# A change to a kernel

A Trainium2 kernel in raw Bass. Each change is traced through the code before it is run; then its result is given, and at the end why.

## The inputs

From the reference program:

~~~python
D_MODEL = 1024
BATCH = 1
SEQ = 1024
DEPTH = 2
N_MIXERS = 2
N_SB = (DEPTH + 1) // 2
N_MLA = DEPTH // 2
HEAD_DIM = 64
N_SB_HEADS = 12
N_MLA_HEADS = 12
MLA_Q_RANK = 768
MLA_KV_RANK = 256
MLA_NOPE = 64
MLA_ROPE = 32
MLA_QK = MLA_NOPE + MLA_ROPE
MLA_V = 64
N_MEM = 256
N_MEM_HEADS = 4
MEM_HEAD_DIM = 64
MEM_Q = N_MEM_HEADS * MEM_HEAD_DIM
MIX_WIDTH = N_SB_HEADS * HEAD_DIM + MEM_Q
SB_IN = 3 * N_SB_HEADS * HEAD_DIM + MEM_Q
MLA_IN = MLA_Q_RANK + MLA_KV_RANK + MLA_ROPE + MEM_Q
D_FF = -(-8 * D_MODEL // (3 * 256)) * 256
Q_BLOCK = 128
ROPE_THETA = 10000.0
EPS = 1e-6
kernel_name = "hybrid_stickbreak_mla_memory_swiglu"
_drawn_inputs = setup_inputs
def setup_inputs(seed: int = 0) -> dict:
    key = jax.random.key(seed)
    ks = iter(jax.random.split(key, 32))
    def w(shape, fan_in, extra=1.0):
        return jax.random.normal(next(ks), shape, jnp.float32) * (fan_in ** -0.5) * extra
    def gain(shape):
        return 1.0 + 0.05 * jax.random.normal(next(ks), shape, jnp.float32)
    res_scale = (2.0 * DEPTH) ** -0.5
    x = jax.random.normal(next(ks), (BATCH, SEQ, D_MODEL), jnp.float32)
    mem = jax.random.normal(next(ks), (BATCH, N_MEM, D_MODEL), jnp.float32)
    offset = jax.random.randint(next(ks), (BATCH, 1), 0, 1024, dtype=jnp.int32)
    positions = offset + jnp.arange(SEQ, dtype=jnp.int32)[None, :]
    return {
        "x": x,
        "mem": mem,
        "positions": positions,
        "ln_attn": gain((DEPTH, D_MODEL)),
        "w_out": w((DEPTH, MIX_WIDTH, D_MODEL), MIX_WIDTH, res_scale),
        "ln_mem": gain((DEPTH, D_MODEL)),
        "w_mem_kv": w((DEPTH, D_MODEL, 2 * MEM_Q), D_MODEL),
        "g_qn_mem": gain((DEPTH, MEM_HEAD_DIM)),
        "g_kn_mem": gain((DEPTH, MEM_HEAD_DIM)),
        "ln_ffn": gain((DEPTH, D_MODEL)),
        "w_ffn_gu": w((DEPTH, D_MODEL, 2 * D_FF), D_MODEL),
        "w_ffn_down": w((DEPTH, D_FF, D_MODEL), D_FF, res_scale),
        "sb_w_in": w((N_SB, D_MODEL, SB_IN), D_MODEL),
        "mla_w_in": w((N_MLA, D_MODEL, MLA_IN), D_MODEL),
        "mla_q_norm": gain((N_MLA, MLA_Q_RANK)),
        "mla_w_q_up": w((N_MLA, MLA_Q_RANK, N_MLA_HEADS * MLA_QK), MLA_Q_RANK),
        "mla_kv_norm": gain((N_MLA, MLA_KV_RANK)),
        "mla_w_kv_up": w((N_MLA, MLA_KV_RANK, N_MLA_HEADS * (MLA_NOPE + MLA_V)), MLA_KV_RANK),
        "mla_g_qn": gain((N_MLA, MLA_QK)),
        "mla_g_kn": gain((N_MLA, MLA_QK)),
    }
def setup_inputs(seed=0):
    import zlib
    import numpy as np
    out = dict(_drawn_inputs(seed))
    spreads = {}
    factors = {'ln_attn': 3.249,
     'ln_mem': 8.0,
     'g_qn_mem': 8.0,
     'g_kn_mem': 8.0,
     'mla_q_norm': 8.0,
     'mla_kv_norm': 8.0,
     'mla_g_qn': 8.0,
     'mla_g_kn': 8.0}
    for name, (base, spread) in spreads.items():
        noise = np.random.default_rng([zlib.crc32(name.encode()), seed]).standard_normal(out[name].shape)
        drawn = base * np.exp(spread * noise) if base else spread * noise
        out[name] = __import__('jax').numpy.asarray(drawn.astype(out[name].dtype))
    for name, factor in factors.items():
        out[name] = (out[name] * factor).astype(out[name].dtype)
    return out
~~~

## The kernel

This version passes the check below. Parts that the changes do not touch are left out, as marked.

~~~python
from contextlib import ExitStack
import concourse.bass as bass
import numpy as np
from concourse import mybir
P = 128
F32 = mybir.dt.float32
F32R = mybir.dt.float32r
I32 = mybir.dt.int32
ALU = mybir.AluOpType
ACT = mybir.ActivationFunctionType
AX = mybir.AxisListType.X
D = 1024
S = 1024
ND, NS = D // P, S // P
HALF = 512
DEPTH = 2
HD = 64
HEADS = 12
PAIRS = HEADS // 2
NOPE, ROPE = 64, 32
QK = NOPE + ROPE
Q_RANK, KV_RANK = 768, 256
MEM, MEM_HEADS = 256, 4
MEM_Q = MEM_HEADS * HD
FF = 2816
NF = FF // P
SB_Q = HEADS * HD
# ... lines 28 to 32 left out
CONST_AT = HT_AT + 2 * ND * S * 4
WORK_AT = CONST_AT + 5 * 1024
X_AT = 229344 - NS * D * 4
class Memory:
    def __init__(self, nc, at, end):
        self.nc, self.at, self.end = nc, at, end
    def __call__(self, name, shape, dtype=F32):
        size = int(np.prod(shape[1:])) * 4
        t = self.nc.alloc_sbuf_tensor_at(name, shape, dtype, offset=self.at)
        self.at += (size + 31) // 32 * 32
# ... lines 43 to 51 stand in the diff
    def __exit__(self, *exc):
        super().__exit__(*exc)
        if exc[0] is None:
            self.nc.clear_and_free_semaphores(self.semaphores)
            self.nc.all_engine_barrier()
# ... lines 57 to 62 left out
class Constants:
    def __init__(self, k, sem):
        self.k, self.t = k, [k["ident"], k["tmp_strict"], k["tmp_causal"], k["tmp_upper"], k["tmp_lower"]]
        self.filled, self.made, self.copied = sem("const_filled"), sem("const_made"), sem("const_copied")
# ... lines 67 to 74 left out
    def on_vector(self, dve):
# ... lines 76 to 79 left out
            if name == "strict":
                dve.tensor_copy(self.k[name][:, P:2 * P], self.t[n][:])
# ... lines 82 to 88 stand in the diff
    NH = ND // 2
    NU = NF
# ... lines 91 to 96 left out
    small = Memory(nc, WORK_AT + 104 * KB, WORK_AT + 104 * KB + 512)
# ... lines 98 to 153 left out
    QUARTERS = ((0, 0), (0, 1), (1, 0), (1, 1))
    LAST = NU - 1
# ... lines 156 to 162 stand in the diff
        (g_in, w_hi_done, w_lo_done, o_hi_done, o_lo_done, w_used, made, mixed, squared, root, inverse, normed, turned,
         b_raw_done, t1_made, t2_made, t3_made, t4_made, x_out) = (
# ... lines 165 to 171 left out
                             "hid_done"))
        left_out = {n: sem(f"left_out_{n}") for n in LEFT}
# ... lines 174 to 182 stand in the diff
        block = ctx.enter_context(nc.Block())
        def pairs(eng, step):
# ... lines 185 to 201 left out
        def wait_used(eng, g):
            p, i = divmod(g, NC)
            if i == NC - 1:
                eng.wait_ge(dn_made, 4 * (p + 1))
            else:
                eng.wait_ge(dn_used, (NC - 1) * p + i + 1)
        @block.sync
        def _(sp):
            def load_gu(i, b):
                sp.dma_start(raw[b][:], gu_rows[:, :, bass.ds(i * 2 * P + b * FF, 2 * P)]).then_inc(gu_in[b], 16)
            def keep(name, i):
                src = mixed_hid[name][:] if name in mixed_hid else hidden({"a11": 0, "a12": 2, "a22": 3, "s3": 1}[name])
                sp.dma_start(a_dram[bass.ds(i * P + LEFT.index(name) * NC * P, P), :], src).then_inc(left_out[name], 16)
# ... lines 215 to 232 left out
            def load_left(g):
                p, i = divmod(g, NC)
                name = DOWN[p][0]
                if g >= RING:
                    sp.wait_ge(a_lo_done, g - RING + 1)
# ... lines 238 to 244 left out
            def load_down(g):
                p, i = divmod(g, NC)
                load_left(g)
                if p < 3:
                    if g >= RING:
                        sp.wait_ge(wd_hi_done, g - RING + 1)
# ... lines 251 to 256 left out
            def store(r, c, p, n):
                rows, cols = quarter(r, c)
# ... lines 259 to 271 stand in the diff
            sp.dma_start(w_raw[0][:, HALF:D], w_out[0:P, HALF:D]).then_inc(w_in[2], 16)
            for c in range(1, ND):
                if c >= 2:
                    sp.wait_ge(w_lo_done, w_split(c - 2))
                sp.dma_start(w_raw[c % 2][:], w_out[c * P:(c + 1) * P, :]).then_inc(w_in[c % 2], 16)
# ... lines 277 to 279 left out
            for t in range(NS):
                sp.dma_start(x[:, t, :], x_dram[t * P:(t + 1) * P, :]).then_inc(x_in[t], 16)
            with nc.allow_non_contiguous_dma("gain"):
                sp.dma_start(gcol[:], gain_columns(gain)).then_inc(g_in, 16)
            def keep_x(t):
                sp.wait_ge(mixed, 2 * (t + 1))
                sp.dma_start(x_att[t * P:(t + 1) * P, :], x[:, t, :]).then_inc(x_out, 16)
# ... lines 287 to 304 left out
            for g in range(RING, NDOWN):
# ... lines 306 to 312 left out
                for m in range(4):
                    for (r, c), at in (((0, 0), 5 + 2 * m), ((0, 1), 23 + m), ((1, 1), 27 + m), ((1, 0), 33 + m)):
                        if g == at:
                            t, cols = 4 * r + m, quarter(r, c)[1]
                            sp.dma_start(x[:, t, cols], x_att[t * P:(t + 1) * P, cols]).then_inc(x_back[r, c], 16)
# ... lines 318 to 321 left out
                if early and g == 5 * NC + 6:
                    sp.wait_ge(summed["t4"], NC)
                    early.load(nc, sp)
                if early and g == 6 * NC + 1:
                    early.load_weights(nc, sp, 3)
                    early.load_gains(nc, sp)
            store(1, 1, 5, 2)
# ... lines 329 to 335 stand in the diff
                u = 2 * i + b
# ... lines 337 to 352 left out
            def shear(i, n, first):
# ... lines 354 to 360 left out
                if n >= 2:
                    pool.wait_ge(sheared, 4 * i + (1, 3)[n - 2])
                if name in mixed_hid:
                    pool.wait_ge(left_out[name], 16 * i + 16)
                pool.tensor_tensor(out, left, right, op).then_inc(sheared, 1)
# ... lines 366 to 404 left out
        def _(act):
# ... lines 406 to 478 left out
            for h, arrived in ((0, w_in[0]), (1, w_in[2])):
                cols = slice(h * HALF, (h + 1) * HALF)
# ... lines 481 to 776 left out
        def _(pe):
# ... lines 778 to 832 left out
            def mix_part(n, c, first, last):
                t, half = n // 2, n % 2
                cols, rows = slice(half * HALF, (half + 1) * HALF), slice(t % 4 * P, (t % 4 + 1) * P)
# ... lines 836 to 889 left out
                step(i, False, False)
# ... lines 891 to 896 stand in the diff
                 query_scale=None):
        self.nc, self.k, self.jobs, self.causal, self.ring = nc, k, jobs, causal, ring
        self.keys_of, self.blocks_of, self.scores, self.values, self.store = keys_of, blocks_of, scores, values, store
        self.p = [[rows_mem(f"{tag}_p{n}_{i}", [P, keys_of(4 * jobs[n][1] + i)]) for i in range(4)] for n in range(ring)]
# ... lines 901 to 906 left out
        self.o_tmp = mem(f"{tag}_o_tmp", [HD, HALF])
        self.o_out = [mem(f"{tag}_o_out{s}", [HD, HALF]) for s in range(2)]
# ... lines 909 to 911 left out
        (self.scores_made, self.raw_max, self.nmax_done, self.exp_done, self.inv_done, self.rows_done,
         self.turned, self.hi_done, self.split_done, self.pv_made, self.tmp_done, self.out_done) = (
# ... lines 914 to 920 stand in the diff
        if plan is None:
# ... lines 922 to 924 left out
        def score_up_to(count):
            nonlocal made
            while made < count:
                exp_up_to(made)
                row_up_to(made - 1)
                steps.append(("S", made // 4, made % 4))
# ... lines 931 to 1014 left out
    def act(self, act, steps, turn=0, extra=None):
        for kind, *step in steps:
            if kind == "P":
                n, i = step
                s, keys = 4 * n + i, self.keys_of(4 * self.jobs[n % self.nj][1] + i)
# ... lines 1020 to 1044 left out
    def dve(self, dve, steps, turn=0, extra=None, ready=None):
        for kind, *step in steps:
            if kind == "S":
                n, i = step
                s, keys = 4 * n + i, self.keys_of(4 * self.jobs[n % self.nj][1] + i)
# ... lines 1050 to 1080 left out
            elif kind == "E":
                n = step[0]
                dve.wait_ge(self.tmp_done, turn * self.nj + n + 1)
                dve.wait_ge(self.stored[n % 2], 16 + 16 * (turn * (self.nj // 2) + n // 2))
                dve.tensor_tensor(self.o_out[n % 2][:], self.o_ps[n % len(self.o_ps)][0:HD, :], self.o_tmp[:],
# ... lines 1086 to 1088 left out
    def begin(self, sp):
        for s in (self.pv_made, self.out_done):
            sp.sem_inc(s, 1)
        for s in self.stored:
            sp.sem_inc(s, 16)
    def sync(self, sp, turn=0):
# ... lines 1095 to 1103 stand in the diff
    return ap.unsqueeze(1).broadcast_to([P, n, w])
class MemoryTiles:
    PIECES = 4
    def __init__(self, nc, tag, raws):
        KB = 1024
        def place(name, at, shape, dtype=F32, base=WORK_AT):
            return Memory(nc, base + int(at * KB), 229344)(f"{tag}_{name}", shape, dtype)
        self.xn, self.junk = place("xn", 0, [P, 4, D]), place("junk", 16, [P, D])
        self.early_junk = place("early_junk", 100, [P, D])
        self.mem_x = place("mem_x", 22, [P, MEM // P, D], F32, HT_AT)
        self.raw = [place(f"raw{n}", at, [P, 2, 2 * MEM_Q], F32, base) for n, (base, at) in enumerate(raws)]
        self.wkv_hi = [place(f"wkv_hi{n}", at, [P, 2, 2 * MEM_Q], F32R) for n, at in enumerate((52, 56, 60, 72))]
        self.wkv_lo = [place(f"wkv_lo{n}", at, [P, 2, 2 * MEM_Q], F32R) for n, at in enumerate((76, 80, 84, 88))]
        self.wq_raw = place("wq_raw", 44, [P, ND, MEM_Q])
        self.wq_hi, self.wq_lo = place("wq_hi", 64, [P, ND, MEM_Q], F32R), place("wq_lo", 92, [P, ND, MEM_Q], F32R)
        small = Memory(nc, WORK_AT + 104 * KB, X_AT)
        self.ss, self.std, self.rstd = (small(f"{tag}_{n}", [P, NS]) for n in ("ss", "std", "rstd"))
        self.mss, self.mstd, self.mrstd = (small(f"{tag}_{n}", [P, MEM // P]) for n in ("mss", "mstd", "mrstd"))
        self.gcol, self.mcol = small(f"{tag}_gcol", [P, ND]), small(f"{tag}_mcol", [P, ND])
        self.small = small
class EarlyMemory:
    def __init__(self, tiles, mem_dram, w_kv, ln, ln_mem):
        self.m, self.mem_dram, self.ln, self.ln_mem = tiles, mem_dram, ln, ln_mem
        self.rows = w_kv.rearrange("(c p) n -> p c n", p=P)
    def enter(self, sem):
        self.m_in, self.w_in = [sem(f"em_in{t}") for t in range(2)], [sem(f"ew_in{n}") for n in range(4)]
# ... lines 1130 to 1163 left out
    def upper_weights(self, act, n):
        act.wait_ge(self.w_in[n], 16)
# ... lines 1166 to 1182 left out
        dve.wait_ge(self.root, 1)
        dve.reciprocal(self.m.rstd[:, 0:4], self.m.std[:, 0:4]).then_inc(self.inverse, 1)
# ... lines 1185 to 1191 stand in the diff
    NM = MEM // P
    NKH, NB, RING = NM * MEM_HEADS, MEM_Q // P, 3
# ... lines 1194 to 1197 left out
    k_hh = place("k_hh", 28, [P, MEM_HEADS, MEM], F32R)
    k_ll = place("k_ll", 32, [P, MEM_HEADS, MEM], F32R)
    v = place("v", 36, [P, NM, MEM_HEADS, 2 * HD], F32R)
# ... lines 1201 to 1212 left out
    with Phase(nc) as ctx:
        sem = lambda n: ctx.semaphore(f"{tag}_{n}")
        x_in = [sem(f"x_in{t}") for t in range(NS)] if x_dram is not None else None
        m_in, w_in, wq_in = [sem(f"m_in{t}") for t in range(NM)], [sem(f"w_in{n}") for n in range(4)], sem("wq_in")
# ... lines 1217 to 1226 left out
        constants = None if early else Constants(k, sem)
# ... lines 1228 to 1230 left out
        turns = [(a, t) for a in range(2) for t in range(NM)]
# ... lines 1232 to 1239 left out
        def _(sp):
            if not early:
                for t in range(NM):
                    sp.dma_start(mem_x[:, t, :], mem_dram[t * P:(t + 1) * P, :]).then_inc(m_in[t], 16)
                for t in range(4):
                    sp.dma_start(x[:, t, :], x_dram[t * P:(t + 1) * P, :]).then_inc(x_in[t], 16)
                for n in range(4):
                    sp.dma_start(m.raw[n][:], kv_rows[:, 2 * n:2 * n + 2, :]).then_inc(w_in[n], 16)
                with nc.allow_non_contiguous_dma("gains"):
                    sp.dma_start(m.mcol[:], gain_columns(ln_mem)).then_inc(col_in, 16)
                    sp.dma_start(m.gcol[:], gain_columns(ln)).then_inc(col_in, 16)
                for t in range(4, NS):
                    sp.dma_start(x[:, t, :], x_dram[t * P:(t + 1) * P, :]).then_inc(x_in[t], 16)
            sp.dma_start(m.wq_raw[:], q_rows).then_inc(wq_in, 16)
            sp.dma_start(gk[:], g_k.partition_broadcast(P)).then_inc(g_in, 16)
# ... lines 1255 to 1260 stand in the diff
                constants.on_pool(pool)
                for n in range(4):
# ... lines 1263 to 1422 left out
        def _(pe):
# ... lines 1424 to 1436 left out
            def project(u, c):
# ... lines 1438 to 1443 left out
                cols = slice(b * P, (b + 1) * P)
# ... lines 1445 to 1502 left out
    mem = Memory(nc, WORK_AT + 40 * KB, WORK_AT + 71 * KB)
    with Phase(nc) as ctx:
        jobs = [(h, half) for h in range(MEM_HEADS) for half in range(2)]
# ... lines 1506 to 1518 stand in the diff
        rq_of = lambda n: rq[:].rearrange("p (t h) -> p t h", h=MEM_HEADS)[:, 4 * jobs[n][1]:4 * jobs[n][1] + 4, jobs[n][0]]
        four_of = lambda ap: ap.rearrange("p (i m) -> p i m", m=MEM)
        block = ctx.enter_context(nc.Block())
        @block.sync
        def _(sp):
            ahead.load(sp)
            for n, (h, half) in enumerate(jobs):
                sp.wait_ge(out_done, n + 1)
                sp.dma_start(ot_dram[SB_Q + h * HD:SB_Q + (h + 1) * HD, half * HALF:(half + 1) * HALF],
# ... lines 1528 to 1535 stand in the diff
                for i in ahead.at.get(n, ()):
                    ahead.lower(pool, i)
                work.pool(pool, n)
# ... lines 1539 to 1611 left out
        def _(dve):
# ... lines 1613 to 1629 left out
            def out(n):
                dve.wait_ge(tmp_done, n + 1)
                if n >= 2:
                    dve.wait_ge(stored[n % 2], 16 * (n // 2))
                dve.tensor_tensor(o_out[n % 2][:], o_ps[0:HD, :], o_tmp[:], ALU.add).then_inc(out_done, 1)
# ... lines 1635 to 1637 left out
            for n in range(NJ):
                work.dve(dve, 2 * n)
                if n + 1 < NJ:
                    inverses(n + 1)
                if n + 2 < NJ:
                    maxima(n + 2)
                lower(n)
                work.dve(dve, 2 * n + 1)
# ... lines 1646 to 1651 stand in the diff
        self.count = len(sources)
    def enter(self, ctx, tag):
        self.loaded = [ctx.semaphore(f"{tag}_loaded{n}") for n in range(self.count)]
        self.hi_done, self.lo_done = ctx.semaphore(f"{tag}_hi_done"), ctx.semaphore(f"{tag}_lo_done")
# ... lines 1656 to 1667 left out
class StickTiles:
    def __init__(self, nc, tag):
        def place(name, at, shape, dtype=F32):
            return Memory(nc, WORK_AT + int(at * 1024), 229344)(f"{tag}_{name}", shape, dtype)
        self.stage = [place(f"{n}32", 4 * i, [P, S]) for i, n in enumerate("qkv")]
        self.q_st, self.k_hh = place("q_st", 12, [P, 2, S], F32R), place("k_hh", 20, [P, 2, S], F32R)
        self.k_ll, self.v = place("k_ll", 128, [P, 2, S], F32R), place("v", 71, [P, NS, 2, HD])
        self.raw = [place(f"raw{i}", 92 + 4 * i, [P, ND, P]) for i in range(3)]
        self.w_hi = [place(f"w_hi{i}", 104 + 4 * i, [P, ND, P], F32R) for i in range(3)]
        self.w_lo = [place(f"w_lo{i}", 116 + 4 * i, [P, ND, P], F32R) for i in range(3)]
    def stage_out(self, dve, what, half, bank):
        dst, cols = self.stage["qkv".index(what)], slice(half * HALF, (half + 1) * HALF)
# ... lines 1680 to 1682 left out
    def upper_half(self, dve, half, part):
        cols = slice(half * HALF, (half + 1) * HALF)
# ... lines 1685 to 1693 left out
    def upper_keys(self, act, half, part):
        cols, r = slice(half * HALF, (half + 1) * HALF), slice((part - 1) * HD, part * HD)
# ... lines 1696 to 1698 left out
    def lower_half(self, dve, half, part):
        cols = slice(half * HALF, (half + 1) * HALF)
# ... lines 1701 to 1709 left out
    def repeat_lower(self, dve, half, h):
        cols = slice(half * HALF, (half + 1) * HALF)
# ... lines 1712 to 1717 left out
class FirstPair:
    UNITS = [("q", 1), ("k", 1), ("v", 1), ("q", 0), ("k", 0), ("v", 0)]
    def __init__(self, tiles, ahead, ht, bank, sources):
        self.t, self.ahead, self.ht, self.bank, self.sources = tiles, ahead, ht, bank, sources
        self.pe_at = {3 + i: (i // 2, i % 2) for i in range(12)}
        self.dve_at = {4: [0], 6: [1], 7: ["h0"], 8: [2], 9: ["h1"], 10: [3], 11: ["h2"], 12: [4], 13: ["h3"], 14: [5]}
    def enter(self, ctx, tag):
        self.filled, self.emptied, self.split_hi, self.lowered, self.next_hi, self.next_lo = (
            ctx.semaphore(f"{tag}_{n}") for n in ("filled", "emptied", "split_hi", "lowered", "next_hi", "next_lo"))
# ... lines 1727 to 1746 left out
    def pe(self, pe, at):
        if at in self.pe_at:
# ... lines 1749 to 1752 left out
            i, cols = "qkv".index(what), slice(half * HALF, (half + 1) * HALF)
# ... lines 1754 to 1777 left out
class LatentKeys:
    def __init__(self, nc, tag, ahead, wk, ht, bank):
        KB = 1024
        self.ahead, self.wk, self.ht, self.bank, self.tag = ahead, wk, ht, bank, tag
        self.k32 = Memory(nc, WORK_AT + int(129.5 * KB), 229344)(f"{tag}_k32", [P, NS, KV_RANK])
        self.k_rope = Memory(nc, WORK_AT + 128 * KB, 229344)(f"{tag}_k_rope", [P, NS, ROPE])
        self.pe_at = {3: 0, 5: 1, 7: 2, 9: 3, 11: 4, 13: 5, 14: 6, 15: 7}
        self.dve_at = {4: (0,), 6: (1,), 8: (2,), 10: (3,), 12: (4,), 14: (5,), 15: (6, 7)}
    def enter(self, ctx, tag):
        self.made, self.copied = ctx.semaphore(f"{tag}_k_made"), ctx.semaphore(f"{tag}_k_copied")
# ... lines 1788 to 1795 left out
    def unit(self, pe, t):
# ... lines 1797 to 1799 left out
        for c in range(ND):
            if t == 0:
                pe.wait_ge(self.ahead.lo_done, c + 1)
            last = product3(pe, self.bank[:, 0:width], self.ht["hi"][:, c, r], self.ht["lo"][:, c, r],
# ... lines 1804 to 1806 left out
        if at in self.pe_at:
            self.unit(pe, self.pe_at[at])
    def dve(self, dve, at):
        for t in self.dve_at.get(at, ()):
# ... lines 1811 to 1817 stand in the diff
    raw, w_hi, w_lo = tiles.raw, tiles.w_hi, tiles.w_lo
    NA, NR, NW, NZ = 4, 6, 3, 6
    above = Memory(nc, WORK_AT + 136 * 1024, 229344)
# ... lines 1821 to 1825 left out
    o_out = [(mem if s else high)(f"{tag}_o_out{s}", [P, HALF]) for s in range(2)]
# ... lines 1827 to 1847 left out
    HEADS = heads_through[-1]
# ... lines 1849 to 1879 left out
    with Phase(nc) as ctx:
        sem = lambda n: ctx.semaphore(f"{tag}_{n}")
        w_in = [sem(f"w_in{i}") for i in range(3)]
        w_hi_done = [sem(f"w_hi_done{i}") for i in range(3)]
        w_lo_done = [sem(f"w_lo_done{i}") for i in range(3)]
        (filled, emptied, split_hi, split_done, scores_made, abs_done, exp_done, soft_done, sp_done, run_added,
         run_hi_done, run_split, sums_made, weight_done, pv_made, out_done, lowered, keys_hi) = (
# ... lines 1887 to 1893 stand in the diff
                eng.wait_ge(sem, n)
        def pairs(eng, step):
            for g in range(PAIRS - 1):
                for t in range(NB):
                    step(t, g, False)
            for t in range(NB + LAG_PV + 1):
                step(t, PAIRS - 1, True)
        def use_count(use, g):
            return UN * g + F0 + (0 if g == PAIRS - 1 else order.index(use))
        @block.sync
        def _(sp):
            def load(i, g):
                sp.dma_start(raw[i][:], rows[:, :, g * P + i * SB_Q:g * P + i * SB_Q + P]).then_inc(w_in[i], 16)
            def store(g):
                for n, c in enumerate((1, 0)):
                    sp.wait_ge(out_done, 2 * g + n + 1)
                    sp.dma_start(ot_dram[g * P:(g + 1) * P, c * HALF:(c + 1) * HALF], o_out[n][:]).then_inc(stored[n], 16)
            for done, count in ((filled, F0 - 1), (emptied, F0 - 1), (split_hi, 1), (lowered, 3), (split_done, 1), (keys_hi, 2)):
                sp.sem_inc(done, count)
            for i in range(3):
                sp.sem_inc(w_in[i], 32)
                sp.sem_inc(w_hi_done[i], 2 if i < 2 else 1)
                sp.sem_inc(w_lo_done[i], 2 if i < 2 else 1)
            for g in range(PAIRS):
                for i in range(3):
                    if g + 2 < PAIRS:
                        sp.wait_ge(w_lo_done[i], g + 2)
# ... lines 1921 to 1927 stand in the diff
                pool.wait_ge(w_hi_done[i], g + 1)
# ... lines 1929 to 1949 left out
        def _(act):
            def upper(i, g):
                act.wait_ge(w_in[i], 16 * (g + 1))
                act.activation(w_hi[i][:], raw[i][:], ACT.Copy).then_inc(w_hi_done[i], 1)
            def values(half):
                tiles.values(act, half, bank).then_inc(emptied, 1)
# ... lines 1956 to 2093 left out
        def _(pe):
            def project(what, half, chunks, g, bank=bank):
                i, cols = "qkv".index(what), slice(half * HALF, (half + 1) * HALF)
# ... lines 2097 to 2181 left out
                beside(t, g, last)
            turn(1)
# ... lines 2184 to 2189 stand in the diff
ROUND = 1.5 * 2.0**23
PI_IN = 3.1415925
def latent_weights(nc, tag):
    mem = Memory(nc, WORK_AT, WORK_AT + 27 * 1024)
# ... lines 2194 to 2200 stand in the diff
    pos_i, pos = over(f"{tag}_pos_i", [P, NS], I32), over(f"{tag}_pos", [P, NS])
    freq, gq, gk = over(f"{tag}_freq", [P, H]), over(f"{tag}_gq", [P, QK]), over(f"{tag}_gk", [P, ROPE])
# ... lines 2203 to 2212 left out
    turns = [(g, c) for g in range(2) for c in range(NK)]
    units = [(b, half) for b in range(NQ) for half in range(2)]
    columns = lambda half: slice(half * HALF, (half + 1) * HALF)
    with Phase(nc) as ctx:
        sem = lambda n: ctx.semaphore(f"{tag}_{n}")
# ... lines 2218 to 2226 left out
        def _(sp):
# ... lines 2228 to 2231 left out
            with nc.allow_non_contiguous_dma("gains and positions"):
                sp.dma_start(pos_i[:], positions.rearrange("b (t p) -> p (b t)", p=P)).then_inc(rope_in, 16)
                sp.dma_start(gcol[:, 0:NQ], gain_columns(q_gain)).then_inc(g_in, 16)
                sp.dma_start(gcol[:, NQ:], gain_columns(kv_gain)).then_inc(g_in, 16)
            sp.dma_start(gq[:], g_q.partition_broadcast(P)).then_inc(rope_in, 16)
            sp.dma_start(gk[:], g_k[NOPE:QK].partition_broadcast(P)).then_inc(rope_in, 16)
# ... lines 2238 to 2243 stand in the diff
                pool.wait_ge(wq_hi_done, b - 1)
                pool.tensor_tensor(wq_lo[b % 2][:], wq_raw[b % 2][:], as_f32(wq_hi[b % 2][:]), ALU.subtract).then_inc(wq_lo_done, 1)
# ... lines 2246 to 2256 left out
        def _(dve):
# ... lines 2258 to 2261 left out
            def lower_query(u):
                b, half = units[u]
                dve.wait_ge(q_hi, u + 1)
                dve.scalar_tensor_tensor(cq["lo"][:, b, columns(half)], psum[u % 4][:], gcol[:, b:b + 1],
                                         as_f32(cq["hi"][:, b, columns(half)]), ALU.mult, ALU.subtract).then_inc(q_lo, 1)
            def lower(n):
                g, c = turns[n]
                dve.wait_ge(hi_done, n + 1)
                dve.scalar_tensor_tensor(ckv["lo"][:, c, columns(g)], psum[6 + n % 2][:], gcol[:, NQ + c:NQ + c + 1],
                                         as_f32(ckv["hi"][:, c, columns(g)]), ALU.mult, ALU.subtract).then_inc(lo_done, 1)
# ... lines 2272 to 2403 left out
def latent_heads(nc, tag, k, w_q_up, w_kv_up, g_k, cq, ckv, table, k_rot, k_ss, q_eps, at, psum, ot_dram):
    mem = Memory(nc, at, 229344)
    low = Memory(nc, HT_AT, CONST_AT)
    NQ, NK = Q_RANK // P, KV_RANK // P
    G, HT, H = NS * 2, NS // 2, ROPE // 2
# ... lines 2409 to 2426 left out
    tiles = lambda n: slice(HT * n, HT * (n + 1))
# ... lines 2428 to 2443 left out
    with Phase(nc) as ctx:
        def scores(pe, h, tile, out):
            rows, keys = slice(tile * P, (tile + 1) * P), (tile + 1) * P
            for at_key in range(0, keys, HALF):
                cols = slice(at_key, min(at_key + HALF, keys))
# ... lines 2449 to 2451 left out
        at_ = Attend(nc, ctx, f"{tag}a", low, psum, k, halves,
# ... lines 2453 to 2456 left out
        sem = lambda n: ctx.semaphore(f"{tag}_{n}")
# ... lines 2458 to 2482 left out
        def _(sp):
# ... lines 2484 to 2498 left out
            with nc.allow_non_contiguous_dma("gains"):
                sp.dma_start(gcol[0:NOPE, 0:1], g_k[0:NOPE].unsqueeze(1)).then_inc(g_in, 16)
            load(1)
            with sp.Fori(0, PAIRS - 2) as g:
                load(g + 2)
                at_.sync(sp, g)
            for h in range(2):
                sp.wait_ge(wq_lo[h], PAIRS)
                load_queries(h, PAIRS - 1)
            sp.wait_ge(wk_lo, PAIRS)
# ... lines 2509 to 2515 stand in the diff
                pool.wait_ge(v_hi, n + 1)
# ... lines 2517 to 2659 left out
        def _(dve):
# ... lines 2661 to 2668 left out
            def prepare(dve, what, g):
# ... lines 2670 to 2702 left out
                elif kind == "kturn":
# ... lines 2704 to 2706 left out
                    cols = columns(half)
# ... lines 2708 to 2720 left out
        def _(pe):
# ... lines 2722 to 2801 left out
            at_.pe(pe, opening, 0, lambda pe, what, g: prepare(pe, what, 0), ready)
            for unit in FIRST_UNITS[-4:]:
                released(unit, 0)
            at_.pe(pe, at_.first_steps, 0, lambda pe, what, g: prepare(pe, what, g + 1), ready, values_ready)
# ... lines 2806 to 2811 stand in the diff
        psum = {b: banks[:, b, :] for b in range(8)}
        psum["pair"] = [banks[:, 2 * i:2 * i + 2, :].rearrange("p a b -> p (a b)") for i in range(2)]
        x_mid = nc.dram_tensor("x_mid", (S, D), F32, kind="Internal").ap()
        ot_dram = nc.dram_tensor("attention_out_t", (D, S), F32, kind="Internal").ap()
        x_att = nc.dram_tensor("x_att", (S, D), F32, kind="Internal").ap()
        a_dram = nc.dram_tensor("hidden_rows", (7 * FF // 2, HALF), F32, kind="Internal").ap()
        k, mem = {}, Memory(nc, CONST_AT, WORK_AT)
# ... lines 2819 to 2821 left out
        mem = Memory(nc, WORK_AT, X_AT)
        for n in ("strict", "causal", "upper", "lower"):
            k["tmp_" + n] = mem("tmp_" + n, [P, P])
        mem = Memory(nc, HT_AT, CONST_AT)
        ht = {h: mem(f"ht_{h}", [P, ND, S], F32R) for h in ("hi", "lo")}
# ... lines 2827 to 2832 stand in the diff
            w_in = (a["sb_w_in"] if layer == 0 else a["mla_w_in"])[0]
            q_mem_at = w_in.shape[1] - MEM_Q
            chunks = w_in.rearrange("(c p) n -> p c n", p=P)
            if layer == 0:
                tiles = StickTiles(nc, f"{tag}s")
                ahead = Ahead(*([t[:] for t in kind] for kind in (tiles.raw, tiles.w_hi, tiles.w_lo)),
                              [chunks[:, :, i * SB_Q:i * SB_Q + P] for i in range(3)], {0: [0], 1: [1], 2: [2]})
                work = FirstPair(tiles, ahead, ht, psum[7], [chunks[:, :, P + i * SB_Q:2 * P + i * SB_Q] for i in range(3)])
            else:
                weights = latent_weights(nc, f"{tag}i")
                place = lambda n, at, dt=F32: Memory(nc, WORK_AT + at * 1024, 229344)(f"{tag}i_{n}", [P, ND, P], dt)
                wq_ring = ([place(f"wq_raw{i}", 92 + 4 * i) for i in range(2)], [place(f"wq_hi{i}", 100 + 4 * i, F32R) for i in range(2)],
                           [place(f"wq_lo{i}", 108 + 4 * i, F32R) for i in range(2)])
                ahead = Ahead(*([t[:, c, :] for c in range(ND)] + [w[:] for w in ws] for t, ws in zip(weights, wq_ring)),
                              [chunks[:, c, Q_RANK:Q_RANK + KV_RANK + ROPE] for c in range(ND)] +
# ... lines 2848 to 2857 stand in the diff
                ckv = {h: mem(f"ckv_{h}", [P, KV_RANK // P, S], F32R) for h in ("hi", "lo")}
                k_rot = mem("k_rot", [P, NS, ROPE])
                k_ss, q_eps = mem("k_ss", [P, NS]), mem("q_eps", [P, NS])
# ... lines 2861 to 2874 stand in the diff
def kernel(**inputs):
# ... lines 2876 to 2889 left out
~~~

## The check

Each version is built for the chip and then run in the instruction-level simulator with its race detector on. The run must end, and the outputs must be finite and agree with the reference within bounds. A version can fail by a data race, a semaphore race, a deadlock, NaN or inf, wrong values, a read of memory that it has not written, or a refusal by the build. The simulator fills memory that was never written with NaN and refuses most reads of bytes that still belong to an earlier tile.

## Change 1, to the kernel above

~~~diff
--- before.py
+++ after.py
@@ -43,9 +43,9 @@
         assert self.at <= self.end, (name, self.at, self.end)
         return t
 class Phase(ExitStack):
-    def __init__(self, nc):
+    def __init__(self, nc, kept=()):
         super().__init__()
-        self.nc, self.semaphores = nc, []
+        self.nc, self.semaphores = nc, list(kept)
     def semaphore(self, name):
         self.semaphores.append(self.nc.alloc_semaphore(name))
         return self.semaphores[-1]
@@ -82,7 +82,7 @@
         last.then_inc(self.copied, 1)
 def gain_columns(gain):
     return gain.rearrange("(c p) -> p c", p=P)
-def project_and_swiglu(nc, tag, k, x, x_dram, x_att, a_dram, ot_dram, w_out, gain, w_gu, w_down, psum, store_to, early):
+def project_and_swiglu(nc, tag, k, x, x_dram, x_att, a_dram, ot_dram, w_out, gain, w_gu, w_down, psum, store_to, early, heads_stored, heads_count, kept):
     KB = 1024
     def place(name, at, shape, dtype=F32, base=WORK_AT, end=X_AT):
         return Memory(nc, base + int(at * KB), end)(f"{tag}_{name}", shape, dtype)
@@ -156,7 +156,8 @@
     def hidden(q):
         fq, h = QUARTERS[q]
         return hid[:, fq, h * HALF:(h + 1) * HALF]
-    with Phase(nc) as ctx:
+    x_stored = nc.alloc_semaphore(f"{tag}_x_stored")
+    with Phase(nc, () if early else kept + [x_stored]) as ctx:
         sem = lambda n: ctx.semaphore(f"{tag}_{n}")
         x_in = [sem(f"x_in{t}") for t in range(NS)]
         w_in, o_in = [sem(f"w_in{s}") for s in range(3)], [sem(f"o_in{s}") for s in range(6)]
@@ -174,9 +175,9 @@
         a_in = [sem(f"a_in{r}") for r in range(RING)]
         x_back = {(r, c): sem(f"x_back{r}{c}") for r in range(2) for c in range(2)}
         d_in = {n: [sem(f"{n}_in{r}") for r in range(RING)] for n in ("b11", "b21", "b22", "b12")}
-        sheared, a_hi_done, a_lo_done, wd_hi_done, wd_lo_done, dn_used, dn_made, d1_done, added, stored = (
+        sheared, a_hi_done, a_lo_done, wd_hi_done, wd_lo_done, dn_used, dn_made, d1_done, added = (
             sem(n) for n in ("sheared", "a_hi_done", "a_lo_done", "wd_hi_done", "wd_lo_done", "dn_used", "dn_made", "d1_done",
-                             "added", "stored"))
+                             "added"))
         summed = {n: sem(f"{n}_summed") for n in ("t1", "t2", "t3", "t4")}
         if early:
             early.enter(sem)
@@ -259,13 +260,16 @@
                 for m in range(4):
                     t = 4 * r + m
                     sp.wait_ge(added, nth_add[p, m, n])
-                    sp.dma_start(store_to[t * P:(t + 1) * P, cols], x[:, t, cols]).then_inc(stored, 16)
+                    sp.dma_start(store_to[t * P:(t + 1) * P, cols], x[:, t, cols]).then_inc(x_stored, 16)
             for name in ("s1", "s2", "s3", "s4"):
                 sp.sem_inc(left_out[name], 16)
             def load_rows(q):
                 r, c = divmod(q, ND)
                 if q >= 6:
                     sp.wait_ge(o_lo_done, q - 5)
+                if q == PAIRS - 1:
+                    for stored in heads_stored:
+                        sp.wait_ge(stored, heads_count)
                 sp.dma_start(o_raw[q % 6][:], ot_dram[c * P:(c + 1) * P, r * HALF:(r + 1) * HALF]).then_inc(o_in[q % 6], 16)
             sp.dma_start(w_raw[0][:, 0:HALF], w_out[0:P, 0:HALF]).then_inc(w_in[0], 16)
             load_rows(0)
@@ -329,7 +333,8 @@
             store(1, 0, 6, 0)
             if early:
                 early.loaded(sp)
-            sp.wait_ge(stored, 16 * 4 * 4)
+            else:
+                sp.wait_ge(x_stored, 16 * 4 * 4)
         @block.gpsimd
         def _(pool):
             def sums(i, b, first):
@@ -891,6 +896,7 @@
             step(NU // 2 - 1, False, True)
             for g in range(NDOWN):
                 down(g)
+    return x_stored
 class Attend:
     def __init__(self, nc, ctx, tag, mem, psum, k, jobs, keys_of, blocks_of, causal, scores, values, store,
                  rows_mem, ring, score_banks, out_banks=(6, 7), plan=None, extras={}, lag=1, wrap=False, low_mem=None,
@@ -914,7 +920,7 @@
             ctx.semaphore(f"{tag}_{n}") for n in (
                 "scores_made", "raw_max", "nmax_done", "exp_done", "inv_done", "rows_done", "turned",
                 "hi_done", "split_done", "pv_made", "tmp_done", "out_done"))
-        self.stored = [ctx.semaphore(f"{tag}_stored{s}") for s in range(2)]
+        self.stored = [nc.alloc_semaphore(f"{tag}_stored{s}") for s in range(2)]
         self.ns, self.nj = 4 * len(jobs), len(jobs)
         self.first = [sum(blocks_of(half) for _, half in jobs[:n]) for n in range(len(jobs) + 1)]
         self.nt = self.first[-1]
@@ -1095,9 +1101,8 @@
         for n, (h, half) in enumerate(self.jobs):
             sp.wait_ge(self.out_done, 1 + turn * self.nj + n + 1)
             sp.dma_start(self.store(h, half, turn), self.o_out[n % 2][:]).then_inc(self.stored[n % 2], 16)
-    def finish(self, sp, turns=1):
-        for s in range(2):
-            sp.wait_ge(self.stored[s], 16 + 16 * turns * (self.nj // 2))
+    def stores(self, turns):
+        return 16 + 16 * turns * (self.nj // 2)
 def wide(ap, n, w):
     return ap.unsqueeze(2).broadcast_to([P, n, w])
 def rows_of(ap, n, w):
@@ -1185,7 +1190,7 @@
     def normalise(self, act, t, x):
         act.wait_ge(self.inverse, 1)
         act.activation(self.m.xn[:, t, :], x[:, t, :], ACT.Copy, scale=self.m.rstd[:, t:t + 1]).then_inc(self.normed, 1)
-def memory_heads(nc, tag, k, m, early, x, x_dram, ln, mem_dram, ln_mem, w_kv, g_q, g_k, w_q, ht, psum, ot_dram, ahead, work):
+def memory_heads(nc, tag, k, m, early, x, x_dram, ln, mem_dram, ln_mem, w_kv, g_q, g_k, w_q, ht, psum, ot_dram, ahead, work, x_stored):
     KB = 1024
     def place(name, at, shape, dtype=F32):
         return Memory(nc, WORK_AT + int(at * KB), X_AT)(f"{tag}_{name}", shape, dtype)
@@ -1255,6 +1260,8 @@
             with nc.allow_non_contiguous_dma("gains"):
                 for a in range(2):
                     sp.dma_start(gq[a * HD:(a + 1) * HD, 0:1], g_q.unsqueeze(1)).then_inc(g_in, 16)
+            if x_stored is not None:
+                sp.wait_ge(x_stored, 16 * 4 * 4)
         @block.gpsimd
         def _(pool):
             if not early:
@@ -1506,13 +1513,15 @@
         NJ, NP = len(jobs), 4
         p = [mem(f"{tag}a_p{s}", [P, 4, MEM]) for s in range(2)]
         pt_hi, pt_lo = [mem(f"{tag}a_pt_hi{s}", [P, HALF], F32R) for s in range(NP)], [mem(f"{tag}a_pt_lo{s}", [P, HALF], F32R) for s in range(NP)]
-        o_tmp, o_out = mem(f"{tag}a_o_tmp", [HD, HALF]), [mem(f"{tag}a_o_out{s}", [HD, HALF]) for s in range(2)]
+        o_tmp = mem(f"{tag}a_o_tmp", [HD, HALF])
+        top = Memory(nc, WORK_AT + (116 if early else 66) * KB, 229344)
+        o_out = [top(f"{tag}a_o_out{s}", [HD, HALF]) for s in range(2)]
         raw_nmx, nmx, rsum, rinv = ([mem(f"{tag}a_{n}{s}", [P, 4]) for s in range(2)] for n in ("raw_nmx", "nmx", "rsum", "rinv"))
         sem = lambda n: ctx.semaphore(f"{tag}a_{n}")
         scores_made, raw_max, nmax_done, exp_done, inv_done, rows_done, turned, hi_done, split_done, pv_made, tmp_done, out_done = (
             sem(n) for n in ("scores_made", "raw_max", "nmax_done", "exp_done", "inv_done", "rows_done", "turned", "hi_done",
                              "split_done", "pv_made", "tmp_done", "out_done"))
-        stored = [sem(f"stored{s}") for s in range(2)]
+        stored = [nc.alloc_semaphore(f"{tag}a_stored{s}") for s in range(2)]
         ahead.enter(ctx, f"{tag}n")
         work.enter(ctx, f"{tag}w")
         s_ps, t_ps, o_ps = psum["pair"], [psum[4], psum[5]], psum[6]
@@ -1528,8 +1537,6 @@
                              o_out[n % 2][:]).then_inc(stored[n % 2], 16)
                 work.sp(sp, n)
             work.arrived(sp)
-            for s in range(2):
-                sp.wait_ge(stored[s], 16 * (NJ // 2))
         @block.gpsimd
         def _(pool):
             for n in range(NJ):
@@ -1646,6 +1653,7 @@
                 if n:
                     out(n - 1)
             out(NJ - 1)
+    return stored
 class Ahead:
     def __init__(self, raw, hi, lo, sources, at):
         self.raw, self.hi, self.lo, self.sources, self.at = raw, hi, lo, sources, at
@@ -1811,7 +1819,7 @@
             dve.wait_ge(self.made, t + 1)
             dve.tensor_copy(self.k32[:, t, :], self.bank[:, 0:KV_RANK])
             dve.tensor_copy(self.k_rope[:, t, :], self.bank[:, KV_RANK:KV_RANK + ROPE]).then_inc(self.copied, 1)
-def stick_breaking(nc, tag, k, w_in_dram, ht, psum, ot_dram, tiles):
+def stick_breaking(nc, tag, k, w_in_dram, ht, psum, ot_dram, tiles, memory_stored):
     mem = Memory(nc, WORK_AT + 28 * 1024, WORK_AT + 71 * 1024)
     high = Memory(nc, WORK_AT + 75 * 1024, WORK_AT + 92 * 1024)
     q_st, k_hh, k_ll, v, stage = tiles.q_st, tiles.k_hh, tiles.k_ll, tiles.v, tiles.stage
@@ -1887,7 +1895,7 @@
             sem(n) for n in ("filled", "emptied", "split_hi", "split_done", "scores_made", "abs_done", "exp_done",
                              "soft_done", "sp_done", "run_added", "run_hi_done", "run_split", "sums_made",
                              "weight_done", "pv_made", "out_done", "lowered", "keys_hi"))
-        stored = [sem(f"stored{s}") for s in range(2)]
+        stored = [nc.alloc_semaphore(f"{tag}_stored{s}") for s in range(2)]
         block = ctx.enter_context(nc.Block())
         def wait(eng, sem, n):
             if n > 0:
@@ -1921,7 +1929,7 @@
                         load(i, g + 2)
                 store(g)
             for s in range(2):
-                sp.wait_ge(stored[s], 16 * PAIRS)
+                sp.wait_ge(memory_stored[s], 16 * MEM_HEADS)
         @block.gpsimd
         def _(pool):
             def lower(i, c, g):
@@ -2184,6 +2192,7 @@
             scores(0)
             scores(1)
             pairs(pe, step)
+    return stored
 TWO_PI = 6.283185307179586
 TURN = (6.28125, float(np.float32(np.int64(0.0019353071795864769 * 2**22) / 2.0**22)))
 TURN += (float(np.float32(TWO_PI - TURN[0] - TURN[1])),)
@@ -2194,7 +2203,7 @@
     width = KV_RANK + ROPE
     return (mem(f"{tag}_wk_raw", [P, ND, width]), mem(f"{tag}_wk_hi", [P, ND, width], F32R),
             mem(f"{tag}_wk_lo", [P, ND, width], F32R))
-def latent_inputs(nc, tag, k, w_dram, q_gain, kv_gain, positions, g_q, g_k, ht, cq, ckv, table, k_rot, k_ss, q_eps, at, psum, keys, ring):
+def latent_inputs(nc, tag, k, w_dram, q_gain, kv_gain, positions, g_q, g_k, ht, cq, ckv, table, k_rot, k_ss, q_eps, at, psum, keys, ring, memory_stored):
     H = ROPE // 2
     NQ, NK = Q_RANK // P, KV_RANK // P
     over = Memory(nc, at, WORK_AT + 92 * 1024)
@@ -2238,6 +2247,8 @@
             for b in range(4, NQ):
                 sp.wait_ge(wq_lo_done, b - 3)
                 load(b)
+            for s in range(2):
+                sp.wait_ge(memory_stored[s], 16 * MEM_HEADS)
         @block.gpsimd
         def _(pool):
             def lower_weights(b):
@@ -2509,7 +2520,6 @@
             load_keys(PAIRS - 1)
             for g in range(PAIRS - 2, PAIRS):
                 at_.sync(sp, g)
-            at_.finish(sp, PAIRS)
         @block.gpsimd
         def _(pool):
             def lower_values(h, n):
@@ -2806,6 +2816,7 @@
             with pe.Fori(1, PAIRS - 1) as g:
                 at_.pe(pe, at_.steps, g, lambda pe, what, g: prepare(pe, what, g + 1), ready, values_ready)
             at_.pe(pe, at_.closing, PAIRS - 1, None, ready, values_ready)
+    return at_.stored, at_.stores(PAIRS)
 def build(nc, a, out):
     with ExitStack() as ctx:
         banks = ctx.enter_context(nc.psum_tensor("banks", [P, 8, HALF], F32))
@@ -2827,6 +2838,7 @@
         x = Memory(nc, X_AT, 229344)("x", [P, NS, D])
         memory = [MemoryTiles(nc, f"l{layer}m", [(base, at) for at in places]) for layer, (base, places) in
                   enumerate(((WORK_AT, (92, 96, 64, 68)), (HT_AT, (30, 34, 38, 30))))]
+        kept, x_stored = [], None
         for layer in range(DEPTH):
             tag = f"l{layer}"
             x_dram = a["x"].rearrange("b s d -> (b s) d") if layer == 0 else x_mid
@@ -2848,10 +2860,10 @@
                               [chunks[:, :, b * P:(b + 1) * P] for b in range(2)],
                               {0: range(4), 1: range(4, 8), 3: [8], 5: [9]})
                 work = LatentKeys(nc, f"{tag}i", ahead, weights, ht, psum[7])
-            memory_heads(nc, f"{tag}m", k, memory[layer], layer > 0, x, x_dram if layer == 0 else None, a["ln_attn"][layer], a["mem"][0], a["ln_mem"][layer], a["w_mem_kv"][layer], a["g_qn_mem"][layer],
-                         a["g_kn_mem"][layer], w_in[:, q_mem_at:], ht, psum, ot_dram, ahead, work)
+            memory_stored = memory_heads(nc, f"{tag}m", k, memory[layer], layer > 0, x, x_dram if layer == 0 else None, a["ln_attn"][layer], a["mem"][0], a["ln_mem"][layer], a["w_mem_kv"][layer], a["g_qn_mem"][layer],
+                         a["g_kn_mem"][layer], w_in[:, q_mem_at:], ht, psum, ot_dram, ahead, work, x_stored)
             if layer == 0:
-                stick_breaking(nc, f"{tag}s", k, w_in, ht, psum, ot_dram, tiles)
+                heads_stored, heads_count = stick_breaking(nc, f"{tag}s", k, w_in, ht, psum, ot_dram, tiles, memory_stored), 16 * PAIRS
             else:
                 mem = Memory(nc, WORK_AT, 229344)
                 cq = {h: mem(f"cq_{h}", [P, Q_RANK // P, S], F32R) for h in ("hi", "lo")}
@@ -2861,14 +2873,16 @@
                 table = mem("rope_table", [P, S])
                 latent_inputs(nc, f"{tag}i", k, w_in[:, 0:q_mem_at], a["mla_q_norm"][0], a["mla_kv_norm"][0],
                               a["positions"], a["mla_g_qn"][0], a["mla_g_kn"][0], ht, cq, ckv, table, k_rot,
-                              k_ss, q_eps, mem.at, psum, work, wq_ring)
-                latent_heads(nc, f"{tag}a", k, a["mla_w_q_up"][0], a["mla_w_kv_up"][0], a["mla_g_kn"][0],
+                              k_ss, q_eps, mem.at, psum, work, wq_ring, memory_stored)
+                heads_stored, heads_count = latent_heads(nc, f"{tag}a", k, a["mla_w_q_up"][0], a["mla_w_kv_up"][0], a["mla_g_kn"][0],
                              cq, ckv, table, k_rot, k_ss, q_eps, mem.at, psum, ot_dram)
-            project_and_swiglu(nc, f"{tag}f", k, x, x_dram, x_att, a_dram, ot_dram, a["w_out"][layer], a["ln_ffn"][layer],
+            kept += memory_stored + heads_stored
+            x_stored = project_and_swiglu(nc, f"{tag}f", k, x, x_dram, x_att, a_dram, ot_dram, a["w_out"][layer], a["ln_ffn"][layer],
                                a["w_ffn_gu"][layer], a["w_ffn_down"][layer], psum,
                                x_mid if layer == 0 else out.rearrange("b s d -> (b s) d"),
                                EarlyMemory(memory[1], a["mem"][0], a["w_mem_kv"][1], a["ln_attn"][1], a["ln_mem"][1])
-                               if layer == 0 else None)
+                               if layer == 0 else None, heads_stored, heads_count, kept)
+            kept.append(x_stored)
 _INS = ["x", "mem", "positions", "ln_attn", "w_out", "ln_mem", "w_mem_kv", "g_qn_mem", "g_kn_mem", "ln_ffn", "w_ffn_gu",
         "w_ffn_down", "sb_w_in", "mla_w_in", "mla_q_norm", "mla_w_q_up", "mla_kv_norm", "mla_w_kv_up", "mla_g_qn",
         "mla_g_kn"]
~~~

### Trace

1. Hunks in order.
- `Phase` takes `kept`, which seeds the list that `clear_and_free_semaphores` clears at exit.
- `project_and_swiglu` takes `heads_stored, heads_count, kept`. It allocates `x_stored` outside the Phase and drops `stored` from the Phase's names.
- `store` increments `x_stored`. `load_rows` waits on `heads_stored` at `q == PAIRS - 1`. The final wait is kept only when `early` is None.
- `Attend.stored` is allocated on `nc`; `finish` becomes `stores`.
- `memory_heads` takes `x_stored` and waits on it in its first block. `o_out` moves from `mem` to a new `top` region, `stored` moves to `nc`, and its end wait is removed.
- `stick_breaking` and `latent_inputs` wait on `memory_stored` at their end. Both heads phases drop their own end wait and return their semaphores.
- `build` threads these values through and collects `kept`.

2. `Phase` and `kept`. In layer 0, `early` is an object, so the list is `()` and nothing late is cleared. In layer 1, `kept` holds l0 memory 2, l0 heads 2, l0 `x_stored` 1, l1 memory 2 and l1 heads 2, plus `[x_stored]`, which makes 10. Each name carries the layer tag, and each semaphore is used in one layer only. At the clear in layer 1 all have been waited for: memory at the end of `stick_breaking` and `latent_inputs`, heads in `load_rows`, l0 `x_stored` in layer 1's `memory_heads`, and l1 `x_stored` in the `else`. `kept` is a list when concatenated, so `kept + [x_stored]` is legal. The total number of semaphores alive cannot be formed from the printed lines.

3. `load_rows` and the heads' stores. `divmod(q, ND)` with ND = 8: q = 0..4 loads chunks 0..4, q = 5 loads chunk 5, the last pair. Could q = 0..4 read `ot_dram` before its stores land? For stick-breaking, chunk g is stored by turn g, and `stored[n]` gets 16 per g. The last out needs a wait for earlier stores of the same `o_out[n]`, and that wait lies in left-out lines. With one store per slot and turn the slot is reused at g + 1, so writing it for g = 5 would require `stored[n] >= 16 * 5`. In `Attend` the printed `dve.wait_ge(self.stored[n % 2], 16 + 16 * (...))` gives exactly that, and the phase barrier carries it. Chunks 6 and 7 hold the memory heads (`SB_Q` = 768 = 6 * 128), which `stick_breaking` and `latent_inputs` wait for: 8 jobs, 4 per slot, 16 * 4 = `16 * MEM_HEADS`. The counts agree.

4. `heads_count`. Layer 0 is `16 * PAIRS` = 96: six stores per slot, and the removed wait used the same number. Layer 1 is `16 + 16 * PAIRS * (nj // 2)`; the 16 comes from `begin`. It equals the old `finish(sp, PAIRS)`. The count closes.

5. `x_stored`. Two quarters per half, 4 tiles each: 16 DMAs, 256 = `16 * 4 * 4`. In layer 1 `sp.wait_ge(x_stored, ...)` sits in `memory_heads`, while `x_mid` is next read as `x_dram` in the later `project_and_swiglu`. The stores read `x` in SBUF, and layer 1's early block reads `x` too. The next SBUF write to the bytes of `x` comes behind this wait and the barrier.

6. `o_out` at its new place. The region `mem = Memory(nc, WORK_AT + 40 * KB, WORK_AT + 71 * KB)` is a bump allocator, and all of its allocations here are printed in the hunk. In bytes above WORK_AT:
- `p`: 2 tiles of 4 * 256 * 4 = 4096, giving 40 to 48 KB.
- `pt_hi`: 4 of 512 * 4 = 2048, giving 48 to 56 KB.
- `pt_lo`: another four, 56 to 64 KB.
- `o_tmp`: 2048, 64 to 66 KB.

Before the change `o_out` came next, 66 to 70 KB, and the statistics followed from 70 KB. Now `o_out` no longer advances `mem.at`. `top` starts at `WORK_AT + (116 if early else 66) * KB`.

7. Question: where do the statistics land in layer 0? `raw_nmx, nmx, rsum, rinv = ([mem(...[P, 4]) for s in range(2)] ...)` now begins at `mem.at` = 66 KB. Each is 16 bytes rounded to 32: `raw_nmx` at 66 KB + 0 and 32, `nmx` at 64 and 96, `rsum` at 128 and 160, `rinv` at 192 and 224. In layer 0 `early` is `layer > 0` = False, so `top` begins at 66 KB too, and `o_out[0]` occupies 66 to 68 KB on partitions 0 to 63. All eight statistics lie inside the first 256 bytes of `o_out[0]`, which is its columns 0 to 63. `Memory.__call__` checks only `self.at <= self.end`, and other tiles overlap on purpose across phases, so no printed assertion refuses this.

8. Run the vector loop. `out(0)` comes at the end of trip n = 1, after `inverses(2)` and `maxima(3)`. It waits only for `tmp_done` (n < 2, no `stored` wait), then writes `o_out[0]` over all statistics of partitions 0 to 63, including those already made for jobs 2 and 3. SP then meets `out_done >= 1` and starts the DMA that reads `o_out[0]`. Trip n = 2 runs `inverses(3)` and `maxima(4)`, which by their names produce statistics within those same 256 bytes. Their bodies are left out, but the statistics are rewritten for each job and the printed wait on `stored[0]` stands only in `out(n)` for n >= 2.

9. Is there an order? The first `stored` wait, `stored[0] >= 16`, is met in `out(2)`, at the end of trip 3, after `maxima(4)` and `maxima(5)`. The Trainium skill says that a DMA's data movement is finished only when its semaphore has its full 16; `out_done` only starts the transfer. So vector statistics writes of trip 2 and the DMA read of `o_out[0]` have nothing between them. In addition, `out(0)` overwrites maxima that the exponent step of job 3 still consumes: no printed wait in `out` concerns that reader. Middle trip n = 4 repeats it with `out(3)` on the other slot and `out(4)` next; the last `out(6)` still overlaps job 7's statistics. Even on a lucky schedule, the values for partitions 0 to 63 are spoilt.

10. Layer 1: `top` is at 116 to 120 KB. `wq_lo` of the ring ends at 108 + 8 = 116 KB, `k_rope` starts at 128 KB. The statistics at 66 KB are then free of `o_out`. That placement closes against the printed tiles, though `latent_inputs`' region at `mem.at` is not printed in full.

11. Layer 0 also leaves the last two stores in flight into `stick_breaking`, whose `mem` spans 28 to 71 KB. Its allocations are left out, so whether 66 to 70 KB is written early there stays open. If it is, only the end-of-phase wait guards it.

12. Weighing. Semaphore lifetimes, counts and DRAM order hold. The certain fault is the overlap of the statistics with `o_out[0]` in layer 0's memory attention: different engines and a DMA touch the same bytes without order, in the first phase that runs. Wrong values would follow behind it, but the race detector should meet the unordered accesses first. The forecast is a data race.

Verdict before the run: it fails with a data race (chance of passing: 4 in 100).

### Result

The version read memory that it had not written, or went out of bounds.

~~~text
RuntimeError: Attempt to read data for sbuf tensor l0ma_nmx1_856 (id: 126) accessed memory that's potentially conflicting with
  - l0ma_o_out0_851 (line 41, 
~~~

## Trying a fix

Step 7 found it: the read of `l0ma_nmx1_856` at 66 KB + 96 meets `l0ma_o_out0_851`, whose allocation is line 41; the message is cut there. The repair must reserve the 4 KB of `o_out` and return the statistics to 70 KB.

~~~diff
--- before.py
+++ after.py
@@ -1516,4 +1516,5 @@
         o_tmp = mem(f"{tag}a_o_tmp", [HD, HALF])
         top = Memory(nc, WORK_AT + (116 if early else 66) * KB, 229344)
+        mem.at = WORK_AT + 70 * KB
         o_out = [top(f"{tag}a_o_out{s}", [HD, HALF]) for s in range(2)]
         raw_nmx, nmx, rsum, rinv = ([mem(f"{tag}a_{n}{s}", [P, 4]) for s in range(2)] for n in ("raw_nmx", "nmx", "rsum", "rinv"))
~~~

The eight statistics take 256 bytes from 70 KB, below the 71 KB end and at their old addresses in both layers, so layer 0's `o_out` at 66 to 70 KB no longer meets them. The main risk is the last two stores, now in flight into `stick_breaking`: its left-out tiles may cover 66 to 70 KB. Keeping layer 0 at 66 while layer 1 moves suggests that these bytes are likely free, so a pass is more likely than not. Chance of passing: 66 in 100.

The patched version passed the check.

The pass confirms the overlap as the fault; the patched version was not run on a chip. The patch cures it and keeps the whole change. "The repair must reserve the 4 KB" and return the statistics "to 70 KB" is too strong: any clear place serves, and layer 1's statistics at 66 KB were already clear. That 66 to 70 KB is free in `stick_breaking` was a guess at left-out lines; the run reported no race there.

## Why change 1 failed

The rule comes from the check's text: most reads of bytes that still belong to an earlier tile are refused, and the text makes no exception for accesses that are ordered.

`out(0)` runs at the end of trip 1, after `maxima(3)`, and writes `o_out[0]` on partitions 0 to 63. The statistics' bytes then belong to `o_out[0]` until a statistic is written there again. The refused read comes after such a write; the reader is likely job 3's exponent, whose line is left out.

Before the change `o_out` came from `mem` itself. Its 4 KB advanced `mem.at`, and that alone kept the statistics apart from it; no wait against `o_out` was needed for them.

On a chip the values would be at risk too (not run): the code gives two live tiles the same bytes, so statistics are overwritten.

The trace in hindsight. Steps 6 to 8 reached the real cause. Step 12 went wrong: "the race detector should meet the unordered accesses first" was assumed, although the check as printed also refuses "most reads of bytes that still belong to an earlier tile", and step 9 had already named statistics overwritten while still to be read. Such a read fails on ownership even where it is ordered, so the refused read should have been weighed beside the data race. Step 12's "in the first phase that runs" is false as well: `memory_heads` opens an earlier `with Phase(nc) as ctx:` before the one that holds `o_out`. Step 2's "each semaphore is used in one layer only" is false for layer 0's `x_stored`: `store` increments it in layer 0 and layer 1's `memory_heads` waits on it, as the same step says later. Its clear in layer 1 is still after that wait.

Step 9 overreaches too. `out(3)` writes `o_out[1]` at 68 to 70 KB, clear of the statistics, so the `out(3)` of trip 4 does not repeat the overwrite; `out(2)` and `out(4)`, at the ends of trips 3 and 5, write `o_out[0]`. That `out(6)` spoils job 7's statistics was not shown either: `inverses(7)` already runs in trip 6, and the later readers are left out.

Step 11's open point, stores in flight into `stick_breaking`, also exists in the patched version, still at 66 to 70 KB; that version passed the check. The step's closing remark is wrong, though: a wait at the end of `stick_breaking` cannot guard against a write early in it.

To carry over. When a tile is moved out of a bump allocator to a fixed address, recompute where the tiles allocated after it now land and compare them with the new place; if one is overwritten before its read, expect this checker's ownership error, and also a race where nothing orders the accesses.
